# A change to a kernel

A Trainium2 kernel in Tile. Each change is traced through the code before it is run; then its result is given, and at the end why.

## The inputs

From the reference program:

~~~python
D_MODEL = 2048
BATCH = 1
SEQ = 512
DEPTH = 2
CHUNK = 64
N_MIXERS = 2
Q_BLOCK = 128
MLA_HEADS = 16
QK_NOPE = 128
QK_ROPE = 64
V_HEAD = 128
Q_LORA = 512
KV_LORA = 512
ROPE_THETA = 10000.0
MLA_QK = QK_NOPE + QK_ROPE
MLA_WIDTH = MLA_HEADS * V_HEAD
MLA_IN = Q_LORA + KV_LORA + QK_ROPE + MLA_WIDTH
ML_HEADS = 8
ML_QK = 128
ML_V = 256
ML_QK_WIDTH = ML_HEADS * ML_QK
ML_WIDTH = ML_HEADS * ML_V
CONV_W = 4
ML_IN = 2 * ML_QK_WIDTH + 2 * ML_WIDTH + 2 * ML_HEADS + ML_WIDTH
ALPHA = (2 * DEPTH) ** 0.25
BETA = (8 * DEPTH) ** -0.25
EPS = 1e-6
kernel_name = 'hybrid_mla_mlstm_deepnorm'
_drawn_inputs = setup_inputs
def setup_inputs(seed: int = 0) -> dict:
    key = jax.random.key(seed)
    ks = jax.random.split(key, 20)
    n_a = (DEPTH + N_MIXERS - 1) // N_MIXERS
    n_b = DEPTH // N_MIXERS
    def nrm(k, shape, scale):
        return jax.random.normal(k, shape, jnp.float32) * scale
    x = nrm(ks[0], (BATCH, SEQ, D_MODEL), 1.0)
    offsets = jax.random.randint(ks[1], (BATCH, 1), 0, 4096, dtype=jnp.int32)
    positions = offsets + jnp.arange(SEQ, dtype=jnp.int32)[None, :]
    mla_w_in = nrm(ks[2], (n_a, D_MODEL, MLA_IN), D_MODEL ** -0.5)
    mla_q_norm = 1.0 + nrm(ks[3], (n_a, Q_LORA), 0.02)
    mla_w_qb = nrm(ks[4], (n_a, Q_LORA, MLA_HEADS * MLA_QK), Q_LORA ** -0.5)
    mla_kv_norm = 1.0 + nrm(ks[5], (n_a, KV_LORA), 0.02)
    mla_w_kvb = nrm(ks[6], (n_a, KV_LORA, MLA_HEADS * (QK_NOPE + V_HEAD)), KV_LORA ** -0.5)
    mla_w_out = nrm(ks[7], (n_a, MLA_WIDTH, D_MODEL), BETA * MLA_WIDTH ** -0.5)
    ml_w_in = nrm(ks[8], (n_b, D_MODEL, ML_IN), D_MODEL ** -0.5)
    ml_conv_w = nrm(ks[9], (n_b, CONV_W, 2 * ML_QK_WIDTH), CONV_W ** -0.5)
    ml_conv_b = nrm(ks[10], (n_b, 2 * ML_QK_WIDTH), 0.02)
    i_bias = nrm(ks[11], (n_b, ML_HEADS), 0.1)
    f_bias = jnp.linspace(3.0, 6.0, ML_HEADS, dtype=jnp.float32)[None, :] + nrm(ks[12], (n_b, ML_HEADS), 0.1)
    ml_gate_b = jnp.concatenate([i_bias, f_bias], axis=-1)
    ml_head_norm = 1.0 + nrm(ks[13], (n_b, ML_WIDTH), 0.02)
    ml_w_out = nrm(ks[14], (n_b, ML_WIDTH, D_MODEL), BETA * ML_WIDTH ** -0.5)
    ln_w = 1.0 + nrm(ks[15], (DEPTH, D_MODEL), 0.02)
    ln_b = nrm(ks[16], (DEPTH, D_MODEL), 0.02)
    return {'x': x, 'positions': positions,
            'mla_w_in': mla_w_in, 'mla_q_norm': mla_q_norm, 'mla_w_qb': mla_w_qb,
            'mla_kv_norm': mla_kv_norm, 'mla_w_kvb': mla_w_kvb, 'mla_w_out': mla_w_out,
            'ml_w_in': ml_w_in, 'ml_conv_w': ml_conv_w, 'ml_conv_b': ml_conv_b,
            'ml_gate_b': ml_gate_b, 'ml_head_norm': ml_head_norm, 'ml_w_out': ml_w_out,
            'ln_w': ln_w, 'ln_b': ln_b}
def setup_inputs(seed=0):
    import zlib
    import numpy as np
    out = dict(_drawn_inputs(seed))
    spreads = {}
    factors = {'mla_q_norm': 8.0, 'mla_kv_norm': 8.0, 'ml_conv_b': 8.0, 'ml_head_norm': 8.0}
    for name, (base, spread) in spreads.items():
        noise = np.random.default_rng([zlib.crc32(name.encode()), seed]).standard_normal(out[name].shape)
        drawn = base * np.exp(spread * noise) if base else spread * noise
        out[name] = __import__('jax').numpy.asarray(drawn.astype(out[name].dtype))
    for name, factor in factors.items():
        out[name] = (out[name] * factor).astype(out[name].dtype)
    return out
~~~

## The kernel

This version passes the check below.

~~~python
import math
from contextlib import ExitStack
import concourse.bass as bass
import concourse.tile as tile
from concourse import mybir
from concourse._compat import with_exitstack
from concourse.masks import make_identity
F32 = mybir.dt.float32
F32R = mybir.dt.float32r
I32 = mybir.dt.int32
AF = mybir.ActivationFunctionType
ALU = mybir.AluOpType
AX = mybir.AxisListType
P = 128
D_MODEL = 2048
SEQ = 512
KT = D_MODEL // P
NTB = SEQ // P
EPS = 1e-6
ALPHA = 4.0 ** 0.25
H0 = 16
NOPE = 128
ROPE = 64
LORA = 512
QK = NOPE + ROPE
Z0 = 2 * LORA + ROPE
H1 = 8
DK = 128
DV = 256
O_K = H1 * DK
O_V = 2 * H1 * DK
O_O = O_V + H1 * DV
O_G = O_O + H1 * DV
O_Z = O_G + 2 * H1
N_H, N_V, N_T, N_E, N_E2 = 52, 12, 16, 3, 3
N_RAW, N_HL = 3, 3
MAGIC = 12582912.0
TWO_PI = 2.0 * math.pi
def _pieces(value, bits):
    out = []
    for b in bits:
        e = math.floor(math.log2(value)) - b + 1
        p = math.floor(value / 2.0 ** e) * 2.0 ** e
        out.append(p)
        value -= p
    return out + [value]
class Task:
    def __init__(self, gen, ready):
        self.gen, self.ready, self.done, self.free = gen, ready, False, False
class Ahead:
    def __init__(self, makers, ahead):
        self.makers, self.ahead, self.items = makers, ahead, []
    def __len__(self):
        return len(self.makers)
    def __getitem__(self, i):
        while len(self.items) < min(i + 1 + self.ahead, len(self.makers)):
            self.items.append(self.makers[len(self.items)]())
        return self.items[i]
class Kern:
    def __init__(self, ctx, tc):
        self.tc, self.nc = tc, tc.nc
        pool = lambda name, **kw: ctx.enter_context(tc.tile_pool(name=name, bufs=1, **kw))
        self.const = pool("const")
        self.wp = pool("wp")
        self.sb = pool("sb")
        self.psp = pool("psp", space=bass.MemoryType.PSUM)
        self.dram = pool("dram", space=bass.MemoryType.DRAM)
        self.n = 0
        self.clk = 0.0
        self.order = None
        self.width = 2
        self.queue, self.active = [], []
    def add(self, gen, delay=0.0):
        t = Task(gen, self.clk + delay)
        self.queue.append(t)
        return t
    def start(self, gen):
        t = Task(gen, self.clk)
        t.free = True
        self.active.append(t)
        self._run(t)
        return t
    def _run(self, t):
        try:
            t.ready = next(t.gen) + self.clk
        except StopIteration:
            t.done = True
            self.active.remove(t)
    def tick(self):
        while True:
            while self.queue and sum(not t.free for t in self.active) < self.width and self.queue[0].ready <= self.clk:
                self.active.append(self.queue.pop(0))
            due = [t for t in self.active if t.ready <= self.clk]
            if not due:
                return
            self._run(min(due, key=lambda t: t.ready))
    def finish(self, t):
        while not t.done:
            if t not in self.active and sum(not a.free for a in self.active) < self.width:
                self.active.append(self.queue.pop(0))
                continue
            self._run(t if t in self.active else self.active[0])
    def name(self, s):
        self.n += 1
        return f"{s}{self.n}"
    def h(self, dt=F32):
        return self.sb.tile([P, SEQ], dt, tag="h", bufs=N_H, name=self.name("h"))
    def v(self, dt=F32):
        return self.sb.tile([P, 516], dt, tag="v", bufs=N_V, name=self.name("v"))
    def t(self, dt=F32):
        return self.sb.tile([P, SEQ], dt, tag="t", bufs=N_T, name=self.name("t"))
    def e(self, dt=F32):
        return self.sb.tile([P, SEQ], dt, tag="e", bufs=N_E, name=self.name("e"))
    def e2(self):
        return self.sb.tile([P, 256], F32, tag="e2", bufs=N_E2, name=self.name("e2"))
    def acc(self):
        return self.psp.tile([P, SEQ], F32, tag="acc", bufs=4, name=self.name("acc"))
    def ps(self):
        return self.psp.tile([P, SEQ], F32, tag="ps", bufs=4, name=self.name("ps"))
    def small(self, w=1, bufs=8):
        return self.const.tile([P, w], F32, tag=f"s{w}", bufs=bufs, name=self.name("s"))
    def behind(self, ins, after):
        for i, a in zip(ins, after):
            self.tc.add_manual_dep(i.ins, a.ins.name, mybir.DependencyInfo(mybir.DependencyClass.NoSync, mybir.DependencyReason.DATA),
                                   reason="issue order")
    def split(self, src, hi, lo):
        a = self.nc.scalar.copy(hi, src)
        b = self.nc.vector.tensor_tensor(lo, src, hi.bitcast(F32), op=ALU.subtract)
        return a, b
    def weights(self, src):
        shape = list(src.shape)
        n = math.prod(shape[1:])
        raw = self.wp.tile([P, 1024], F32, tag="raw", bufs=N_RAW, name=self.name("raw"))
        hi = self.wp.tile([P, 1024], F32R, tag="whi", bufs=N_HL, name=self.name("whi"))
        lo = self.wp.tile([P, 1024], F32R, tag="wlo", bufs=N_HL, name=self.name("wlo"))
        if len(shape) == 3:
            view = lambda a: a[:, :n].rearrange("p (k c) -> p k c", k=shape[1])
            self.nc.sync.dma_start(view(raw), src)
        else:
            view = lambda a: a[:, :n].rearrange("p (k h c) -> p k h c", k=shape[1], h=shape[2])
            r = view(raw)
            for k in range(shape[1]):
                self.nc.sync.dma_start(r[:, k], src[:, k])
        ins = self.split(raw[:, :n], hi[:, :n], lo[:, :n])
        if self.order is not None:
            self.behind(ins, self.order)
        return view(hi), view(lo)
    def tp(self, out, in_, ident):
        self.nc.tensor.transpose(out, in_, ident)
    def mm(self, out, lhsT, rhs, start, stop):
        self.nc.tensor.matmul(out, lhsT, rhs, start=start, stop=stop)
        self.clk += math.prod(rhs.shape[1:]) / 2400.0
    def mm3(self, out, a, b, start, stop):
        self.mm(out, a[0], b[0], start, False)
        self.mm(out, a[0], b[1], False, False)
        self.mm(out, a[1], b[0], False, stop)
    def gemm_b(self, w, row0, col0, x, ncol=2, kts=4):
        nk = len(x)
        out = [self.acc() for _ in range(ncol)]
        for k0 in range(0, nk, kts):
            src = w[row0 + k0 * P : row0 + (k0 + kts) * P, col0 : col0 + ncol * P]
            wh, wl = self.weights(src.rearrange("(k p) c -> p k c", p=P))
            for j in range(ncol):
                js = slice(j * P, (j + 1) * P)
                for k in range(kts):
                    kk = k0 + k
                    self.mm3(out[j], (wh[:, k, js], wl[:, k, js]), x[kk], kk == 0, kk == nk - 1)
                    if k % 2:
                        self.tick()
        return out
    def gemm_a(self, w, col0, x, toks, last=1):
        nk = len(x)
        out = {tb: self.acc() for tb in toks}
        units = []
        for k0 in range(0, nk, 2):
            src = w[k0 * P : (k0 + 2) * P, col0 : col0 + 512]
            src = src.rearrange("(k p) c -> p k c", p=P)
            if nk - 2 * last <= k0 < nk - 2 * N_HL:
                raw = self.wp.tile([P, 1024], F32, tag="raw", bufs=N_RAW, name=self.name("raw"))
                raw = raw.rearrange("p (k c) -> p k c", k=2)
                self.nc.sync.dma_start(raw, src)
                wk = [(self.h(F32R), self.h(F32R)) for _ in range(2)]
                for k in range(2):
                    self.split(raw[:, k], *wk[k])
            else:
                wh, wl = self.weights(src)
                wk = [(wh[:, k], wl[:, k]) for k in range(2)]
            units += [(k0 + k, x[k0 + k], wk[k]) for k in range(2)]
            if nk - 2 * last <= k0 < nk - 2:
                continue
            for i, tb in enumerate(toks):
                s = slice(tb * P, (tb + 1) * P)
                for kk, (xh, xl), wk in units:
                    self.mm3(out[tb], (xh[:, s], xl[:, s]), wk, kk == 0, kk == nk - 1)
                self.tick()
            units = []
        return out
    def rsqrt_small(self, a, w=1):
        nc = self.nc
        y = self.small(w)
        nc.gpsimd.tensor_tensor(y, a, self.mhalf[:, :w], op=ALU.pow)
        return self.newton(y, a, self.small(w), nc.vector)
    def newton(self, y, a, t, eng):
        eng.tensor_tensor(t, y, y, op=ALU.mult)
        eng.tensor_tensor(t, t, a, op=ALU.mult)
        eng.tensor_scalar(t, t, -0.5, 1.5, ALU.mult, ALU.add)
        eng.tensor_tensor(y, y, t, op=ALU.mult)
        return y
    def constants(self):
        nc = self.nc
        c = self.const
        self.ident = c.tile([P, P], F32, name="ident")
        make_identity(nc, self.ident)
        self.ones = c.tile([P, P], F32, name="ones")
        nc.gpsimd.memset(self.ones, 1.0)
        self.mhalf = c.tile([P, 4], F32, name="mhalf")
        nc.gpsimd.memset(self.mhalf, -0.5)
        self.half_pi = c.tile([P, 1], F32, name="half_pi")
        nc.gpsimd.memset(self.half_pi, math.pi / 2)
        warm = c.tile([P, 1], F32, name="warm")
        nc.scalar.copy(warm, self.half_pi)
    def params(self, rope_c, q_norm, kv_norm, conv_w, conv_b, head_norm, gate_b, ln_w, ln_b):
        nc = self.nc
        c = self.const
        self.rope_c = c.tile([P, 2], F32, name="rope_c")
        nc.gpsimd.dma_start(self.rope_c, rope_c)
        rows = self.e()
        loads = [(conv_w[0].rearrange("j (c p) -> (j c) p", p=P), 64), (conv_b[0].rearrange("(c p) -> c p", p=P), 16),
                 (head_norm[0].rearrange("(c p) -> c p", p=P), 16), (ln_w[0].rearrange("(c p) -> c p", p=P), 16),
                 (ln_b[0].rearrange("(c p) -> c p", p=P), 16)]
        r0 = 0
        for src, n in loads:
            nc.gpsimd.dma_start(rows[r0 : r0 + n, 0:P], src)
            r0 += n
        nc.gpsimd.dma_start(rows[0:4, P : 2 * P], q_norm[0].rearrange("(c p) -> c p", p=P))
        nc.gpsimd.dma_start(rows[4:8, P : 2 * P], kv_norm[0].rearrange("(c p) -> c p", p=P))
        tp = self.ps()
        self.tp(tp[:, 0:P], rows[:, 0:P], self.ident)
        self.tp(tp[:, P : P + 8], rows[0:8, P : 2 * P], self.ident[0:8, 0:8])
        par = c.tile([P, P + 8], F32, name="par")
        nc.vector.tensor_copy(par, tp[:, : P + 8])
        self.conv_w = lambda j, ct: par[:, j * 16 + ct : j * 16 + ct + 1]
        self.conv_b = lambda ct: par[:, 64 + ct : 65 + ct]
        self.head_norm = lambda vt: par[:, 80 + vt : 81 + vt]
        self.lnw0 = lambda kt: par[:, 96 + kt : 97 + kt]
        self.lnb0 = lambda kt: par[:, 112 + kt : 113 + kt]
        self.q_norm = lambda j: par[:, 128 + j : 129 + j]
        self.kv_norm = lambda j: par[:, 132 + j : 133 + j]
        self.gate_b = c.tile([P, 1], F32, name="gate_b")
        nc.gpsimd.dma_start(self.gate_b[64:72, :], gate_b[0, 0:H1].rearrange("(h o) -> h o", o=1))
        nc.gpsimd.dma_start(self.gate_b[96:104, :], gate_b[0, H1 : 2 * H1].rearrange("(h o) -> h o", o=1))
    def rope_tables(self, positions):
        nc, V = self.nc, self.nc.vector
        pi = self.e(I32)
        nc.gpsimd.dma_start(pi, positions[0:1, :].broadcast_to([P, SEQ]))
        x, q, cos, sin = self.e(), self.e(), self.v()[:, :SEQ], self.v()[:, :SEQ]
        V.tensor_copy(x, pi)
        V.tensor_scalar(x, x, self.rope_c[:, 0:1], None, ALU.mult)
        big = _pieces(TWO_PI * 4096.0, (12, 12))
        two = _pieces(TWO_PI, (12, 12))
        q1 = self.e()
        def rounded(out, scale):
            V.tensor_scalar(out, x, scale, MAGIC, ALU.mult, ALU.add)
            V.tensor_scalar(out, out, MAGIC, None, ALU.subtract)
        def less(k, c):
            V.scalar_tensor_tensor(x, k, -c, x, op0=ALU.mult, op1=ALU.add)
        rounded(q1, 1.0 / (TWO_PI * 4096.0))
        less(q1, big[0])
        less(q1, big[1])
        rounded(q, 1.0 / TWO_PI)
        for c in two:
            less(q, c)
        less(q1, big[2])
        V.tensor_scalar(x, x, 3.1415925, -3.1415925, ALU.min, ALU.max)
        nc.scalar.activation(sin, x, AF.Sin, scale=self.rope_c[:, 1:2])
        V.scalar_tensor_tensor(q, x, -1.0, x, op0=ALU.mult, op1=ALU.max)
        nc.scalar.activation(cos, q, AF.Sin, bias=self.half_pi[:, 0:1], scale=-1.0)
        self.cos, self.sin = cos, sin
    def rope(self, src, n, use):
        nc = self.nc
        a, b, s = self.e(), self.e(), self.e()
        nc.vector.tensor_tensor(b[:n], src, self.sin[:n], op=ALU.mult)
        for r in range(0, n, 32):
            nc.gpsimd.dma_start(s[r ^ 32 : (r ^ 32) + 32], b[r : r + 32])
        nc.vector.tensor_tensor(a[:n], src, self.cos[:n], op=ALU.mult)
        yield 5.0
        nc.vector.tensor_tensor(a[:n], a[:n], s[:n], op=ALU.add)
        use(a)
    def load_x(self, x):
        nc = self.nc
        def get(kt):
            st = self.t()
            s3 = st.rearrange("p (b c) -> p b c", c=P)
            nc.sync.dma_start(s3, x[0, :, kt * P : (kt + 1) * P].rearrange("(b p) c -> p b c", p=P))
            tp = self.ps()
            for tb in range(NTB):
                self.tp(tp[:, tb * P : (tb + 1) * P], s3[:, tb], self.ident)
            hi, lo = self.h(F32R), self.h(F32R)
            self.order = self.split(tp, hi, lo)
            return hi, lo
        return get
    def rmsnorm_t(self, psums, w, alloc, out):
        nc = self.nc
        c = [self.t() for _ in range(4)]
        for j in range(4):
            nc.scalar.copy(c[j], psums[j])
        s = None
        for j in range(4):
            sq = self.e()
            nc.scalar.activation(sq, c[j], AF.Square)
            if s is not None:
                nc.vector.tensor_tensor(sq, sq, s, op=ALU.add)
            s = sq
        yield 12.0
        tot = self.ps()
        self.mm(tot, self.ones, s, True, True)
        a, y = self.e(), self.e()
        nc.vector.tensor_scalar(a, tot, 1.0 / LORA, EPS, ALU.mult, ALU.add)
        nc.scalar.sqrt(y, a)
        nc.vector.reciprocal(y, y)
        self.newton(y, a, self.e(), nc.vector)
        for j in range(4):
            nc.vector.scalar_tensor_tensor(c[j], c[j], w(j), y, op0=ALU.mult, op1=ALU.mult)
            hi, lo = alloc(), alloc()
            self.split(c[j], hi, lo)
            out.append((hi, lo))
    def mla(self, x, positions, w_in, w_qb, w_kvb, load_params):
        nc = self.nc
        get = self.load_x(x)
        xT = []
        def lora(col0, first):
            ps = [self.acc() for _ in range(4)]
            for k0 in range(0, KT, 2):
                wk = []
                for n in (1, 1) if first and k0 == 0 else (2,):
                    while first and len(xT) < min(k0 + len(wk) + (1 if k0 == 0 else 2), KT):
                        xT.append(get(len(xT)))
                    src = w_in[(k0 + len(wk)) * P : (k0 + len(wk) + n) * P, col0 : col0 + LORA]
                    wh, wl = self.weights(src.rearrange("(k p) c -> p k c", p=P))
                    wk += [(wh[:, k], wl[:, k]) for k in range(n)]
                while first and len(xT) < min(k0 + 4, KT):
                    xT.append(get(len(xT)))
                steps = [(j, k) for j in range(4) for k in range(2)]
                if first and k0 < KT - 2:
                    steps.sort(key=lambda a: a[1])
                for j, k in steps:
                    js = slice(j * P, (j + 1) * P)
                    self.mm3(ps[j], (wk[k][0][:, js], wk[k][1][:, js]), xT[k0 + k], k0 + k == 0, k0 + k == KT - 1)
                self.tick()
            return ps
        ckv, cq = [], []
        c_ps = lora(LORA, True)
        self.order = None
        load_params()
        norms = [self.add(self.rmsnorm_t(c_ps, self.kv_norm, lambda: self.v(F32R)[:, :SEQ], ckv))]
        c_ps = lora(0, False)
        norms.append(self.add(self.rmsnorm_t(c_ps, self.q_norm, lambda: self.h(F32R), cq)))
        self.rope_tables(positions)
        raw = self.wp.tile([P, 1024], F32, tag="raw", bufs=N_RAW, name="kr_raw")
        nc.sync.dma_start(raw.rearrange("p (k c) -> p k c", c=ROPE),
                          w_in[:, 2 * LORA : Z0].rearrange("(k p) c -> p k c", p=P))
        kr_ps = self.acc()
        r3 = raw.rearrange("p (k c) -> p k c", c=ROPE)
        for half in range(2):
            wt = self.wp.tile([P, 1024], F32R, tag="whi", bufs=N_HL, name=f"kr_w{half}")
            w3 = wt.rearrange("p (k c) -> p k c", c=P)
            src = r3[:, half * 8 : half * 8 + 8]
            self.split(src, w3[:, :, 0:ROPE], w3[:, :, ROPE:P])
            for k in range(8):
                kk = half * 8 + k
                self.mm(kr_ps, w3[:, k], xT[kk][0], kk == 0, False)
                self.mm(kr_ps, w3[:, k], xT[kk][1], False, kk == KT - 1)
        kr = self.e()
        nc.scalar.copy(kr[0:ROPE], kr_ps[ROPE:P])
        nc.vector.tensor_tensor(kr[0:ROPE], kr_ps[0:ROPE], kr[0:ROPE], op=ALU.add)
        krh, krl = self.v(F32R)[:, :SEQ], self.v(F32R)[:, :SEQ]
        def k_stack(r):
            nc.scalar.copy(krh[0:ROPE], r[0:ROPE])
            nc.scalar.copy(krh[ROPE:P], r[0:ROPE])
            nc.vector.tensor_tensor(krl[0:ROPE], r[0:ROPE], krh[0:ROPE].bitcast(F32), op=ALU.subtract)
            nc.vector.tensor_tensor(krl[ROPE:P], r[0:ROPE], krh[0:ROPE].bitcast(F32), op=ALU.subtract)
        norms.append(self.start(self.rope(kr[0:ROPE], ROPE, k_stack)))
        g = []
        for p in range(KT // 2):
            for ps in self.gemm_b(w_in, 0, Z0 + 256 * p, xT):
                sz = self.h()
                nc.scalar.activation(sz, ps, AF.Silu)
                g.append(sz)
        for t in norms:
            self.finish(t)
        qv = w_qb.rearrange("(k p) (h c) -> p k h c", p=P, c=QK)
        kv = w_kvb.rearrange("(k p) (h c) -> p k h c", p=P, c=2 * NOPE)
        for grp in range(H0 // 4):
            hs = slice(4 * grp, 4 * grp + 4)
            v_ps = [self.acc() for _ in range(NTB)]
            for k0 in range(0, 4, 2):
                wh, wl = self.weights(kv[:, k0 : k0 + 2, hs, NOPE:])
                for k in range(2):
                    ch, cl = ckv[k0 + k]
                    w2 = (wh[:, k].rearrange("p h c -> p (h c)"), wl[:, k].rearrange("p h c -> p (h c)"))
                    for tb in range(NTB):
                        s = slice(tb * P, (tb + 1) * P)
                        self.mm3(v_ps[tb], (ch[:, s], cl[:, s]), w2, k0 + k == 0, k0 + k == 3)
                        if tb % 2:
                            self.tick()
            vt = []
            for tb in range(NTB):
                hi, lo = self.h(F32R), self.h(F32R)
                self.split(v_ps[tb], hi, lo)
                vt.append((hi, lo))
            for pair in range(2):
                ps2 = slice(4 * grp + 2 * pair, 4 * grp + 2 * pair + 2)
                def project(view, c):
                    out = [self.acc() for _ in range(2)]
                    wh, wl = self.weights(view)
                    for j in range(2):
                        for k in range(4):
                            self.mm3(out[j], (wh[:, k, j], wl[:, k, j]), c[k], k == 0, k == 3)
                            if k % 2:
                                self.tick()
                    res = []
                    for j in range(2):
                        hi, lo = self.h(F32R), self.h(F32R)
                        self.split(out[j], hi, lo)
                        res.append((hi, lo))
                    return res
                kt = project(kv[:, :, ps2, 0:NOPE], ckv)
                qt = project(qv[:, :, ps2, 0:NOPE], cq)
                wh, wl = self.weights(qv[:, :, ps2, NOPE:QK])
                wh, wl = (w.rearrange("p k h c -> p k (h c)") for w in (wh, wl))
                r_ps = self.acc()
                for k in range(4):
                    self.mm3(r_ps, (wh[:, k], wl[:, k]), cq[k], k == 0, k == 3)
                self.tick()
                qr = [self.h(F32R), self.h(F32R)]
                def q_stack(r, qr=qr):
                    for j in range(2):
                        a, b = slice(64 * j, 64 * j + 64), slice(64 - 64 * j, 128 - 64 * j)
                        nc.scalar.copy(qr[j][a], r[a])
                        nc.vector.tensor_tensor(qr[j][b], r[a], qr[j][a].bitcast(F32), op=ALU.subtract)
                rot = self.start(self.rope(r_ps, P, q_stack))
                for j in range(2):
                    hh = 2 * pair + j
                    vs = [(hi[:, hh * P : (hh + 1) * P], lo[:, hh * P : (hh + 1) * P]) for hi, lo in vt]
                    i = 4 * grp + hh
                    g[i] = g[i], self.add(self.attend(qt[j], kt[j], qr[j], (krh, krl), vs, g[i], rot))
        return g
    def attend(self, q, k, qr, kr, vs, g, rot):
        nc = self.nc
        scale = QK ** -0.5
        while not rot.done:
            yield 1.0
        yield 1.5
        big, mid, low = self.t(), self.t(), self.t()
        pt = [mid[:, 384:512], low[:, 0:256], mid[:, 0:384], big]
        for bi in range(NTB):
            n = (bi + 1) * P
            qs = slice(bi * P, (bi + 1) * P)
            s = self.ps()
            self.mm3(s[:, :n], (q[0][:, qs], q[1][:, qs]), (k[0][:, :n], k[1][:, :n]), True, False)
            self.mm(s[:, :n], qr[:, qs], kr[0][:, :n], False, False)
            self.mm(s[:, :n], qr[:, qs], kr[1][:, :n], False, True)
            nc.vector.memset(s[0:64, n - 64 : n], -3.0e38)
            m, b, tot, r = (self.small() for _ in range(4))
            nc.vector.tensor_reduce(m, s[:, :n], AX.X, ALU.max, negate=True)
            nc.vector.tensor_scalar(b, m, scale, None, ALU.mult)
            nc.scalar.activation(pt[bi], s[:, :n], AF.Exp, bias=b, scale=scale, accum_out=tot)
            nc.vector.reciprocal(r, tot)
            nc.vector.tensor_scalar(pt[bi], pt[bi], r, None, ALU.mult)
            yield 1.3 if bi < 3 else 5.0
        hi = [self.t(F32R) for _ in range(3)]
        lo = [self.t(F32R) for _ in range(3)]
        part = lambda a: [a[0], a[1][:, 0:384], a[2][:, 0:256], a[1][:, 384:512]]
        hi, lo = part(hi), part(lo)
        for kb in range(NTB):
            tp = self.ps()
            n = (NTB - kb) * P
            for bi in range(kb, NTB):
                self.tp(tp[:, (bi - kb) * P : (bi - kb + 1) * P], pt[bi][:, kb * P : (kb + 1) * P], self.ident)
                self.clk += 0.107
            self.split(tp[:, :n], hi[kb], lo[kb])
            yield 1.2 if kb < 3 else 3.0
        o = self.ps()
        for kb in range(NTB):
            self.mm3(o[:, kb * P :], vs[kb], (hi[kb], lo[kb]), kb == 0, kb == NTB - 1)
        nc.vector.tensor_tensor(g, o, g, op=ALU.mult)
    def out_proj(self, w_out, g, resid, finish, last=1):
        nc = self.nc
        r, tasks = {}, []
        stats = {tb: self.const.tile([P, 4, 6], F32, tag="bn", bufs=4, name=self.name("bn")) for tb in range(NTB)}
        blocks = [((0, 1, 2, 3), 0), ((0, 1, 2, 3), 1)] + [(p, c) for p in ((0, 1), (2, 3)) for c in (2, 3)]
        for toks, cb in blocks:
            for tb in toks:
                t = r[tb, cb] = self.t()
                resid(tb, cb, t)
            out = self.gemm_a(w_out, cb * 512, g, toks, last if toks[0] == 2 and cb == 3 else 1)
            for tb in toks:
                t = r[tb, cb]
                nc.vector.scalar_tensor_tensor(t, t, ALPHA, out[tb], op0=ALU.mult, op1=ALU.add)
                nc.vector.bn_stats(stats[tb][:, cb], t)
            if cb == 3:
                moments = {}
                for tb in toks:
                    mv, a = self.small(2, 4), self.small()
                    nc.vector.bn_aggr(mv, stats[tb])
                    nc.vector.tensor_scalar(a, mv[:, 1:2], EPS, None, ALU.add)
                    moments[tb] = mv[:, 0:1], self.rsqrt_small(a)
                tasks.append(self.add(finish(toks, r, moments)))
        return tasks
    def gates(self, w_in, x):
        nc = self.nc
        raw = self.wp.tile([P, 1024], F32, tag="raw", bufs=N_RAW, name="g_raw")
        r3 = raw[:, : KT * 16].rearrange("p (k c) -> p k c", c=16)
        nc.sync.dma_start(r3, w_in[:, O_G:O_Z].rearrange("(k p) c -> p k c", p=P))
        ps = self.acc()
        for half in range(2):
            wt = self.wp.tile([P, 1024], F32R, tag="whi", bufs=N_HL, name=f"g_w{half}")
            nc.gpsimd.memset(wt.bitcast(F32), 0.0)
            w4 = wt.rearrange("p (k a b c) -> p k a b c", a=2, b=2, c=32)
            src = r3[:, half * 8 : half * 8 + 8].rearrange("p k (b c) -> p k b c", c=H1)
            self.split(src, w4[:, :, 0, :, 0:H1], w4[:, :, 1, :, 0:H1])
            w3 = wt.rearrange("p (k c) -> p k c", c=P)
            for k in range(8):
                kk = half * 8 + k
                self.mm(ps, w3[:, k], x[kk][0], kk == 0, False)
                self.mm(ps, w3[:, k], x[kk][1], False, kk == KT - 1)
        return self.gate_rows(ps)
    def gate_rows(self, ps):
        nc, V = self.nc, self.nc.vector
        tmp, gi, lf = self.e(), self.h(), self.h()
        nc.scalar.activation(tmp[0:8], ps[64:72], AF.Identity, bias=self.gate_b[64:72])
        V.tensor_tensor(gi[0:8], ps[0:8], tmp[0:8], op=ALU.add)
        nc.scalar.activation(tmp[32:40], ps[96:104], AF.Identity, bias=self.gate_b[96:104])
        f = self.e()
        V.tensor_tensor(f[0:8], ps[32:40], tmp[32:40], op=ALU.add)
        a, s = self.e(), self.e()
        f, a, s, lf8, gi8 = f[0:8], a[0:8], s[0:8], lf[0:8], gi[0:8]
        V.scalar_tensor_tensor(a, f, -1.0, f, op0=ALU.mult, op1=ALU.min)
        nc.scalar.activation(a, a, AF.Exp)
        V.tensor_scalar(s, a, 2.0, None, ALU.add)
        V.reciprocal(s, s)
        V.tensor_tensor(s, s, a, op=ALU.mult)
        V.tensor_tensor(a, s, s, op=ALU.mult)
        V.tensor_scalar(lf8, a, 1.0 / 17, None, ALU.mult)
        for d in range(15, 1, -2):
            V.scalar_tensor_tensor(lf8, lf8, 1.0 / d, a, op0=ALU.add, op1=ALU.mult)
        V.scalar_tensor_tensor(s, lf8, 1.0, s, op0=ALU.add, op1=ALU.mult)
        V.tensor_scalar(f, f, 0.0, None, ALU.min)
        V.scalar_tensor_tensor(lf8, s, -2.0, f, op0=ALU.mult, op1=ALU.add)
        m, cum, one = self.h(), self.e(), self.e()
        m8, cum, one = m[0:8], cum[0:8], one[0:8]
        nc.gpsimd.memset(one, 1.0)
        V.tensor_tensor_scan(m8, lf8, gi8, 0.0, op0=ALU.add, op1=ALU.max)
        rows = self.h()
        nc.gpsimd.memset(rows[0:64], 0.0)
        nc.scalar.activation(rows[32:40], m8, AF.Exp, scale=-1.0)
        self.R = [self.dram.tile([H1, SEQ - sb * P], F32, name=f"decay{sb}") for sb in range(NTB)]
        for sb in range(NTB):
            n = SEQ - sb * P
            ts = slice(sb * P, SEQ)
            V.tensor_tensor_scan(cum[:, :n], one[:, :n], lf8[:, ts], 0.0, op0=ALU.mult, op1=ALU.add)
            V.tensor_tensor(rows[0:8, sb * P : (sb + 1) * P], gi8[:, sb * P : (sb + 1) * P], cum[:, 0:P], op=ALU.subtract)
            c = self.t()[0:8, :n]
            V.tensor_tensor(c, cum[:, :n], m8[:, ts], op=ALU.subtract)
            nc.gpsimd.dma_start(self.R[sb], c)
        yield 30.0
        tp = self.ps()
        for sb in range(NTB):
            self.tp(tp[:, sb * 64 : (sb + 1) * 64], rows[0:64, sb * P : (sb + 1) * P], self.ident[0:64, 0:64])
        gt = self.h()
        V.tensor_copy(gt[:, 0:256], tp[:, 0:256])
        self.gt = gt[:, 0:256].rearrange("p (s c) -> p s c", c=64)
    def conv_silu(self, ps, ct):
        nc, V = self.nc, self.nc.vector
        a, y = self.e(), self.e()
        V.tensor_scalar(a, ps, self.conv_w(3, ct), self.conv_b(ct), ALU.mult, ALU.add)
        for d in range(1, 4):
            V.scalar_tensor_tensor(a[:, d:], ps[:, : SEQ - d], self.conv_w(3 - d, ct), a[:, d:], op0=ALU.mult, op1=ALU.add)
        nc.scalar.activation(y, a, AF.Sigmoid)
        nc.gpsimd.tensor_tensor(a, a, y, op=ALU.mult)
        hi, lo = self.h(F32R), self.h(F32R)
        self.split(a, hi, lo)
        return hi, lo
    def gate_out(self, w_in, x, hd):
        nc, V = self.nc, self.nc.vector
        out = []
        o_ps = self.gemm_b(w_in, 0, O_O + hd * DV, x)
        eo = []
        for ps in o_ps:
            y = self.h()
            nc.scalar.activation(y, ps, AF.Sigmoid)
            eo.append(y)
        z_ps = self.gemm_b(w_in, 0, O_Z + hd * DV, x)
        for y, ps in zip(eo, z_ps):
            t = self.e()
            nc.scalar.activation(t, ps, AF.Sigmoid)
            V.tensor_tensor(t, ps, t, op=ALU.mult)
            nc.gpsimd.tensor_tensor(y, y, t, op=ALU.mult)
            out.append(y)
        return out
    def cell(self, hd, q, k, vs, gate, gscr):
        nc, V = self.nc, self.nc.vector
        part = lambda a: [a[0], a[1][:, 0:384], a[2][:, 0:256], a[1][:, 384:512]]
        d = part([self.t() for _ in range(3)])
        hi = part([self.t(F32R) for _ in range(3)])
        lo = part([self.t(F32R) for _ in range(3)])
        for sb in range(NTB):
            nc.gpsimd.dma_start(d[sb], self.R[sb][hd : hd + 1, :].broadcast_to([P, SEQ - sb * P]))
        yield 3.0
        for sb in range(NTB):
            n = SEQ - sb * P
            nc.scalar.activation(d[sb], d[sb], AF.Exp, bias=self.gt[:, sb, hd : hd + 1])
            nc.gpsimd.affine_select(out=d[sb][:, 0:P], in_=d[sb][:, 0:P], compare_op=ALU.is_ge, fill=0.0,
                                    base=0, pattern=[[1, P]], channel_multiplier=-1)
            s = self.ps()
            ss = slice(sb * P, (sb + 1) * P)
            self.mm3(s[:, :n], (k[0][:, ss], k[1][:, ss]), (q[0][:, sb * P :], q[1][:, sb * P :]), True, True)
            V.scalar_tensor_tensor(d[sb], s[:, :n], DK ** -0.5, d[sb], op0=ALU.mult, op1=ALU.mult)
            self.split(d[sb], hi[sb], lo[sb])
            yield 1.5 if sb < 3 else 2.0
        c0 = (hd % 2) * 258
        hn = {}
        def values(tb):
            hp = self.ps()
            for sb in range(tb + 1):
                blk = slice((tb - sb) * P, (tb - sb + 1) * P)
                sh, sl = hi[sb][:, blk], lo[sb][:, blk]
                vh, vl = vs[sb]
                self.mm(hp[:, 0:258], sh, vh[:, c0 : c0 + 258], sb == 0, False)
                self.mm(hp[:, 0:258], sl, vh[:, c0 : c0 + 258], False, False)
                self.mm(hp[:, 0:256], sh, vl[:, c0 : c0 + 256], False, sb == tb)
            rd, ss, a = self.small(), self.small(), self.small()
            V.tensor_copy(a, hp[:, 256:257])
            V.scalar_tensor_tensor(a, a, -1.0, a, op0=ALU.mult, op1=ALU.max)
            V.tensor_tensor(a, a, self.gt[:, tb, 32 + hd : 33 + hd], op=ALU.max)
            V.reciprocal(rd, a)
            t = hn[tb] = self.e2()
            nc.scalar.activation(t, hp[:, 0:DV], AF.Square, scale=rd, accum_out=ss)
            V.tensor_scalar(ss, ss, 1.0 / DV, EPS, ALU.mult, ALU.add)
            y = self.rsqrt_small(ss)
            V.tensor_tensor(y, y, rd, op=ALU.mult)
            V.tensor_scalar(t, hp[:, 0:DV], y, None, ALU.mult)
        def turn(tb):
            tp = self.ps()
            for j in range(2):
                self.tp(tp[:, j * P : (j + 1) * P], hn[tb][:, j * P : (j + 1) * P], self.ident)
                self.clk += 0.107
            ts = slice(tb * P, (tb + 1) * P)
            for j in range(2):
                V.scalar_tensor_tensor(gate[j][:, ts], tp[:, j * P : (j + 1) * P], self.head_norm(2 * hd + j),
                                       gate[j][:, ts], op0=ALU.mult, op1=ALU.mult)
        for tb in range(NTB):
            values(tb)
            yield 4.0
            if tb:
                turn(tb - 1)
        yield 3.0
        turn(NTB - 1)
        if gscr is not None:
            for i in range(2):
                nc.sync.dma_start(gscr[(2 * hd + i) * P : (2 * hd + i + 1) * P], gate[i])
    def v_block(self, w_in, x, pair, toks):
        out = self.gemm_a(w_in, O_V + pair * 512, x, toks)
        res = {}
        for tb in toks:
            hi, lo = self.v(F32R), self.v(F32R)
            self.nc.gpsimd.memset(hi.bitcast(F32), 1.0)
            view = lambda a: a.rearrange("p (h c) -> p h c", c=258)[:, :, 0:DV]
            self.split(out[tb].rearrange("p (h c) -> p h c", c=DV), view(hi), view(lo))
            res[tb] = (hi, lo)
        return res
    def mlstm(self, w_in, x, gscr, late):
        tasks = []
        for pair in range(H1 // 2):
            if pair == 0:
                vs = self.v_block(w_in, x, 0, (0, 1))
                vs.update(self.v_block(w_in, late, 0, (2, 3)))
                rows = self.add(self.gates(w_in, x))
            else:
                vs = self.v_block(w_in, x, pair, (0, 1, 2, 3))
            gate = self.gate_out(w_in, x, 2 * pair)
            q_ps = self.gemm_b(w_in, 0, pair * 256, x)
            q = [self.conv_silu(q_ps[j], 2 * pair + j) for j in range(2)]
            k_ps = self.gemm_b(w_in, 0, O_K + pair * 256, x)
            k = [self.conv_silu(k_ps[j], 8 + 2 * pair + j) for j in range(2)]
            if pair == 0:
                self.finish(rows)
            for j in range(2):
                hd = 2 * pair + j
                if j:
                    gate = self.gate_out(w_in, x, hd)
                t = self.add(self.cell(hd, q[j], k[j], vs, gate, gscr if pair < 3 else None))
                tasks.append((t, gate))
        return tasks
@with_exitstack
def hybrid_trunk_kernel(ctx: ExitStack, tc: tile.TileContext, x, positions, mla_w_in, mla_q_norm, mla_w_qb, mla_kv_norm,
                        mla_w_kvb, mla_w_out, ml_w_in, ml_conv_w, ml_conv_b, ml_gate_b, ml_head_norm, ml_w_out,
                        ln_w, ln_b, rope_c, out):
    K = Kern(ctx, tc)
    nc = tc.nc
    K.constants()
    params = lambda: K.params(rope_c, mla_q_norm, mla_kv_norm, ml_conv_w, ml_conv_b, ml_head_norm, ml_gate_b, ln_w, ln_b)
    n1 = K.dram.tile([SEQ, D_MODEL], F32, name="n1")
    gscr = K.dram.tile([D_MODEL, SEQ], F32, name="gscr")
    rows = lambda a, tb, cb: a[tb * P : (tb + 1) * P, cb * 512 : (cb + 1) * 512]
    g = K.mla(x, positions, mla_w_in[0], mla_w_qb[0], mla_w_kvb[0], params)
    x1 = []
    def resid0(tb, cb, t):
        nc.scalar.dma_start(t, rows(x[0], tb, cb))
    turned = {(0, 1): 0, (2, 3): 0}
    class Turned:
        def __len__(self):
            return KT
        def __getitem__(self, kt):
            while turned[2, 3] < min(kt + 3, KT):
                K._run(second)
            return x1[kt]
    def finish0(toks, r, moments):
        for tb in toks:
            for cb in range(4):
                t = r[tb, cb]
                nc.vector.tensor_scalar(t, t, moments[tb][0], moments[tb][1], ALU.subtract, ALU.mult)
                nc.gpsimd.dma_start(rows(n1, tb, cb), t)
        yield 5.0
        t0 = toks[0] * P
        for kt in range(KT):
            if toks[0] == 0:
                x1.append((K.h(F32R), K.h(F32R)))
            tp = K.ps()
            for i, tb in enumerate(toks):
                K.tp(tp[:, i * P : (i + 1) * P], r[tb, kt // 4][:, (kt % 4) * P : (kt % 4 + 1) * P], K.ident)
                K.clk += 0.107
            y = K.e2()
            if toks[0] and kt % 2:
                nc.scalar.activation(y, tp[:, :256], AF.Identity, bias=K.lnb0(kt), scale=K.lnw0(kt))
            else:
                nc.vector.tensor_scalar(y, tp[:, :256], K.lnw0(kt), K.lnb0(kt), ALU.mult, ALU.add)
            K.split(y, x1[kt][0][:, t0 : t0 + 256], x1[kt][1][:, t0 : t0 + 256])
            turned[toks] = kt + 1
            yield 0.4 if toks[0] else 1.0
    def g0(i):
        def f():
            t, task = g[i]
            K.finish(task)
            hi, lo = K.h(F32R), K.h(F32R)
            K.split(t, hi, lo)
            return hi, lo
        return f
    first, second = K.out_proj(mla_w_out[0], Ahead([g0(i) for i in range(H0)], 2), resid0, finish0)
    K.finish(first)
    K.width = 1
    cells = K.mlstm(ml_w_in[0], x1, gscr, Turned())
    def bcast(src, cb):
        t = K.h()
        nc.scalar.dma_start(t, src[0:1, cb * 512 : (cb + 1) * 512].broadcast_to([P, 512]))
        return t
    def g1(i):
        def f():
            task, gate = cells[i // 2]
            K.finish(task)
            hi, lo = K.h(F32R), K.h(F32R)
            t = gate[i % 2]
            if i < 12:
                t = K.wp.tile([P, 1024], F32, tag="raw", bufs=N_RAW, name=K.name("g_raw"))[:, :SEQ]
                nc.sync.dma_start(t, gscr[i * P : (i + 1) * P])
            K.split(t, hi, lo)
            return hi, lo
        return f
    ln0 = {}
    def resid1(tb, cb, t):
        nc.scalar.dma_start(t, rows(n1, tb, cb))
        if cb not in ln0:
            ln0[cb] = bcast(ln_w[0:1], cb), bcast(ln_b[0:1], cb)
        w, b = ln0[cb]
        nc.gpsimd.tensor_tensor(t, t, w, op=ALU.mult)
        nc.gpsimd.tensor_tensor(t, t, b, op=ALU.add)
    ln1 = {}
    def finish1(toks, r, moments):
        for tb in toks:
            for cb in range(4):
                if cb not in ln1:
                    ln1[cb] = bcast(ln_w[1:2], cb), bcast(ln_b[1:2], cb)
                w, b = ln1[cb]
                t = r[tb, cb]
                nc.vector.scalar_tensor_tensor(t, t, moments[tb][0], w, op0=ALU.subtract, op1=ALU.mult)
                nc.vector.scalar_tensor_tensor(t, t, moments[tb][1], b, op0=ALU.mult, op1=ALU.add)
                nc.sync.dma_start(rows(out[0], tb, cb), t)
                yield 2.0
    for t in K.out_proj(ml_w_out[0], Ahead([g1(i) for i in range(KT)], 2), resid1, finish1, 5):
        K.finish(t)
_INS = ["x", "positions", "mla_w_in", "mla_q_norm", "mla_w_qb", "mla_kv_norm", "mla_w_kvb", "mla_w_out", "ml_w_in",
        "ml_conv_w", "ml_conv_b", "ml_gate_b", "ml_head_norm", "ml_w_out", "ln_w", "ln_b"]
def _rope_constants():
    import numpy as np
    p = np.arange(P)
    freq = 10000.0 ** (-2.0 * (p % 32) / ROPE)
    return np.stack([freq, np.where(p % 64 < 32, 1.0, -1.0)], axis=1).astype(np.float32)
def kernel(**inputs):
    import numpy as _np
    import concourse.bacc as _bacc
    from concourse.bass_utils import run_bass_kernel_spmd as _run
    nc = _bacc.Bacc("TRN2", target_bir_lowering=False, num_devices=1)
    arrays, args = {}, []
    given = [(name, _np.ascontiguousarray(inputs[name])) for name in _INS] + [("rope_c", _rope_constants())]
    for name, a in given:
        arrays[f"in_{name}_dram"] = a
        args.append(nc.dram_tensor(f"in_{name}_dram", a.shape, mybir.dt.from_np(a.dtype), kind="ExternalInput").ap())
    args.append(nc.dram_tensor("out_0_dram", (1, SEQ, D_MODEL), F32, kind="ExternalOutput").ap())
    with tile.TileContext(nc) as tc:
        hybrid_trunk_kernel(tc, *args)
    r = _run(nc, [arrays], core_ids=[0])
    return r.results[0]["out_0_dram"]
~~~

## The check

Each version is built for the chip and then run in the instruction-level simulator with its race detector on. The run must end, and the outputs must be finite and agree with the reference within bounds. A version can fail by a data race, a semaphore race, a deadlock, NaN or inf, wrong values, a read of memory that it has not written, or a refusal by the build. The simulator fills memory that was never written with NaN and refuses most reads of bytes that still belong to an earlier tile. Tile gives a tile its slot at its first write; tiles of one tag take their slots in the order in which the code first writes them, while other ready work may be reordered; a deadlock over slots is found when the kernel is built. The race detector takes semaphore waits and drains, with what follows from them, as order. Queue order serves between TensorE's matmuls and transposes, except in the row-tile case below; on another engine it does not order a compute instruction's write after an earlier compute instruction's read, whatever the distance. It also counts as data races, when nothing orders them, two engines on one PSUM bank and 32-partition quadrant, reads included; two matmuls from different row tiles of one tiling mode into one bank and quadrant; and two Pool instructions in which different Q7 cores both read or both write the same 16 partitions, the cores being counted from each operand's start partition. A wait on an engine's compute instruction covers its earlier compute instructions. Most reads of SBUF or PSUM bytes last written under another tensor's name are refused, padding included.

## Change 1, to the kernel above

~~~diff
--- before.py
+++ after.py
@@ -34,6 +34,8 @@
 O_Z = O_G + 2 * H1
 N_H, N_V, N_T, N_E, N_E2 = 52, 12, 16, 3, 3
 N_RAW, N_HL = 3, 3
+N_H = 49
+N_T = 19
 MAGIC = 12582912.0
 TWO_PI = 2.0 * math.pi
 def _pieces(value, bits):
~~~

### Trace

1. The single hunk adds two module constants after `N_RAW, N_HL = 3, 3`.
   - `N_H = 49` overrides 52: slots of tag "h", used by `h()`, in SBUF.
   - `N_T = 19` overrides 16: slots of tag "t", used by `t()`, in SBUF.
   - No PSUM bank, semaphore, shape or index is edited.

2. Space: an "h" tile and a "t" tile are both `[P, SEQ]` at 4 bytes, 2048 B per partition. Before, 52 + 16 = 68 slots; after, 49 + 19 = 68 slots, 139264 B either way. The SBUF total does not move, so a refusal for lack of space has no ground here.

3. Tag "t": three more slots only let a first write happen earlier. Tile makes the waits when a slot is reused, and no code indexes a slot number. Nothing on this tag can newly block.

4. Tag "h": is there a point where the code holds more than 49 at once? In `mla`, `load_x` writes `hi, lo = self.h(F32R), self.h(F32R)` for 16 kt: 32 tiles. `rmsnorm_t` for the query path allocates through `lambda: self.h(F32R)`, 4 × 2 = 8 tiles of `cq`. The gate loop writes `sz = self.h()` for 8 × 2 = 16 tiles. The sum is 56, above both 49 and the passing 52, so the order of release decides.

5. Order of first writes: the q-norm task is added after `lora(0, False)`. Its first segment runs at the first tick of gate product p = 0, then yields 12.0. One `gemm_b` of p advances `clk` by 2 × 16 × 3 × 512/2400 = 20.5, so the task resumes inside p = 0 and writes all 8 `cq` tiles before `nc.scalar.activation(sz, ps, AF.Silu)` of g0. Held before g0: 32 + 8 = 40.

6. When do these 40 leave? `gemm_b(w_in, 0, Z0 + 256 * p, xT)` reads every xT hi and lo on each p, the last being p = 7. `cq` is read later still, by `project` and `r_ps`. Each `g` tile lives into `attend`. So no "h" slot is released before matmuls of p = 7.

7. Passing count, 52: g0 to g11 (p = 0 to 5) take slots 41 to 52. g12 and g13 cannot be written, so the two accumulators of p = 6 stay held. Tag "acc" has `bufs=4`, so p = 7 takes the other two, its matmuls finish, xT is released and the four remaining Silus run. It fits exactly, which agrees with the constant 52.

8. Changed count, 49: nine `sz` tiles fit, g0 to g8. p = 4 yields g8 and g9; g8 takes slot 49, and g9 finds none. The accumulator behind g9 is read only by that Silu, so it stays held: one acc slot.

9. p = 5: two accumulators take their slots, matmuls run, and their Silus (g10, g11) queue behind g9 for the same tag. Acc held: 3. p = 6: `out[0]` takes the fourth slot at its first matmul in the `j = 0` pass. `out[1]` needs a fifth at `j = 1`, still within k0 = 0. It waits for g9's Silu to free an accumulator.

10. Can reordering escape? The Silu of g9 needs an xT slot; xT needs p = 7; p = 7 needs accumulators, which are first written in code order after `out[1]` of p = 6; that needs the Silu of g9. Earlier acc users (`c_ps`, `kr_ps`) are already evacuated and hold nothing that could be returned. The cycle is closed on every schedule.

11. Could `sz` share with any other release? `rope_tables`, `rope` and the kv-norm use tags "e", "v", "t" and "ps", not "h". No other "h" tile exists this early, so nothing else returns a slot.

12. Later phases (the mLSTM cells, the `out_proj` weight splits and `bcast`) also draw on "h", but the build cannot order the code past the MLA gate loop. The cycle of step 10 is certain and is found when the scheduler allocates slots, ahead of any simulated run. The forecast is a deadlock over "h" and "acc".

Verdict before the run: it deadlocks (chance of passing: 3 in 100).

### Result

The version deadlocked.

~~~text
DeadlockException: Deadlock detected!
Tile v1481_6681 (needed by I-6683, InstMemset from kernel.py::669) is waiting for a slot of tag 'v' of pool 'sb' (bufs=12); all of that tag's slots are held by v126_684, v127_685, v128_689, v129_690, v130_694, v131_695, v132_699, v133_700, v149_827, v150_828, v154_890, v155_891.
Tile h258_1583 (needed by I-1584, InstActivation from kernel.py::389) is waiting for a slot of tag 'h' of pool 'sb' (bufs=49); all of that tag's slots are held by h14_112, h15_113, h182_1022, h183_1023, h184_1027, h185_1028, h186_1032, h187_1033, h188_1037, h189_1038, h193_1077, h194_1079, h209_1203, h210_1205, h21_129, h225_1329, h226_1331, h22_130, h241_1455, h242_1457, h257_1581, h25_140, h26_141, h32_181, h33_182, h36_192, h37_193, h43_233, h44_234, h47_244, h48_245, h54_285, h55_286, h58_296, h59_297, h65_337, h66_338, h69_348, h70_349, h76_389, h77_390, h7_95, h80_400, h81_401, h87_441,  [cut]
Tile whi287_1804 (needed by I-1807, InstTensorCopy from kernel.py::129) is waiting for a slot of tag 'whi' of pool 'wp' (bufs=3); all of that tag's slots are held by whi278_1714, whi281_1744, whi284_1774.
Tile acc276_1712 (needed by I-1731, InstMatmult from kernel.py::153) is waiting for a slot of tag 'acc' of pool 'psp' (bufs=4); all of that tag's slots are held by acc244_1460, acc259_1585, acc260_1586, acc275_1711.
Tile raw299_1899 (needed by I-1902, InstDMACopy from kernel.py::140) is waiting for a slot of tag 'raw' of pool 'wp' (bufs=3); all of that tag's slots are held by raw286_1803, raw293_1839, raw296_1869.
If the tiles on a line above must be live at the same time, raise bufs= for their tag or give some of them another tag.
  line 811, in kernel: with tile.TileContext(nc) as tc:
~~~

## Trying a fix

Steps 8 to 10 found this fault: `h258_1583`, bufs=49, is g9's Silu output; `acc276_1712` waits behind the four acc holders of step 9. A repair can house three gate tiles elsewhere. The three slots added to "t" fit; g0 to g2 are consumed first.

~~~diff
--- before.py
+++ after.py
@@ -386,5 +386,5 @@
         for p in range(KT // 2):
             for ps in self.gemm_b(w_in, 0, Z0 + 256 * p, xT):
-                sz = self.h()
+                sz = self.t() if len(g) < 3 else self.h()
                 nc.scalar.activation(sz, ps, AF.Silu)
                 g.append(sz)
~~~

With g0 to g2 in "t", g3 to g11 fill the nine "h" slots left, and the last four gates wait in accumulators as with 52. "t" keeps 16 slots for `attend`, the passing count, and the SBUF total is unchanged. The risk is later phases on 49 "h" slots: the first `out_proj` beside unfinished attention, and the last block, counted at 32 + 8 + 8 = 48. Both appear to fit. Chance of passing: 86 in 100.

The patched version passed the check.

The run confirms that 49 "h" and 19 "t" slots serve once g0 to g2 sit in "t"; the patched version was not run on a chip. The pass shows only that the counts for `out_proj` suffice, not that they are exact. The patch cures the fault. It gives up the three extra "t" slots until the first `out_proj` splits those gates. Three `cq` tiles in "t" might also serve, untested.

## Why change 1 failed

The deciding rule comes from the check's text and the message: first writes of a tag follow code order, and a full tag waits. A tile whose reader waits for a slot therefore keeps its own.

Before the change, 52 "h" slots protected the gate loop: all but the last four gates fitted, and those four could wait in the "acc" tiles while p = 7 finished and released xT. The patched line keeps that balance with 49, since three gates move to "t". The wait on 'v' is a later memset, likely a consequence.

On a chip. The build stops while the instructions are being ordered, so no program exists and nothing reaches a chip.

The trace in hindsight. The trace's forecast of a deadlock over "h" and "acc" was right. Step 8 decided it: "g8 takes slot 49, and g9 finds none", and step 9 carried it to "`out[1]` needs a fifth at `j = 1`". Recounted, 68 × 2048 = 139264 bytes, 96 × 512/2400 = 20.48 and 52 − 40 = 12 gates, so steps 2, 5 and 7 hold. The failing run bears out that the `cq` tiles come before g0 and that no other release of "h" breaks the cycle. The wait on 'v' was not forecast. The patched version shows that the slots taken from "h" were usable for gates under tag "t", at the same SBUF total.

To carry over. When a change lowers a tag's `bufs`, add up the tiles live together and follow which tiles, such as the PSUM accumulators here, stay unread while the next tile of that tag waits. An equal SBUF total says nothing about this: slots that one tag gains serve another tag's tiles only if those tiles are moved to it.
